# A change to a kernel

A Trainium2 kernel in Tile. Each change is traced through the code before it is run; then its result is given, and at the end why.

## The inputs

From the reference program:

~~~python
D_MODEL = 2048
BATCH = 1
SEQ = 256
DEPTH = 2
CTX_LEN = 256
GRID_W = 64
N_MIXERS = 3
RMS_EPS = 1e-6
F32 = jnp.float32
DN_DK = 128
DN_DV = 128
DN_HK = D_MODEL // 128
DN_HV = 2 * DN_HK
DN_QK = DN_HK * DN_DK
DN_VW = DN_HV * DN_DV
DN_CONV_CH = 2 * DN_QK + DN_VW
DN_CONV_K = 5
DN_CHUNK = 64
DN_PROJ = DN_CONV_CH + DN_VW + 4 * DN_HV
DA_DK = 128
DA_H = D_MODEL // (2 * DA_DK)
DA_QK = 2 * DA_H * DA_DK
DA_VW = DA_H * 2 * DA_DK
DA_PROJ = 2 * DA_QK + 2 * DA_VW
DA_BLOCK = 128
ROPE_THETA = 10000.0
NA_DH = 128
NA_H = D_MODEL // NA_DH
NA_W = NA_H * NA_DH
NA_PROJ = 4 * NA_W
NA_WR = 8
NA_WC = 16
kernel_name = 'hybrid_dit_deltanet_diffattn_natten'
_drawn_inputs = setup_inputs
def setup_inputs(seed: int = 0) -> dict:
    key = jax.random.key(seed)
    ks = iter(jax.random.split(key, 32))
    nrm = lambda shape, scale: jax.random.normal(next(ks), shape, F32) * scale
    n_dn = len(range(0, DEPTH, N_MIXERS))
    n_da = len(range(1, DEPTH, N_MIXERS))
    n_na = len(range(2, DEPTH, N_MIXERS))
    x = nrm((BATCH, SEQ, D_MODEL), 1.0)
    c = nrm((BATCH, D_MODEL), 1.0)
    ctx = nrm((BATCH, CTX_LEN, D_MODEL), 1.0)
    c_ctx = nrm((D_MODEL,), 1.0)
    norm_w = 1.0 + nrm((DEPTH, D_MODEL), 0.02)
    ada_w = nrm((DEPTH, D_MODEL, 3 * D_MODEL), D_MODEL ** -0.5)
    ada_b = nrm((DEPTH, 3 * D_MODEL), 0.02)
    dn_w_in = nrm((n_dn, D_MODEL, DN_PROJ), D_MODEL ** -0.5)
    dn_conv_w = nrm((n_dn, DN_CONV_CH, DN_CONV_K), DN_CONV_K ** -0.5)
    dn_a_log = jnp.log(jax.random.uniform(next(ks), (n_dn, 2, DN_HV), F32, 1.0, 16.0))
    dt = jnp.exp(jax.random.uniform(next(ks), (n_dn, 2, DN_HV), F32, math.log(1e-3), math.log(1e-1)))
    dn_dt_bias = dt + jnp.log(-jnp.expm1(-dt))
    dn_onorm_w = 1.0 + nrm((n_dn, DN_DV), 0.02)
    dn_w_out = nrm((n_dn, DN_VW, D_MODEL), DN_VW ** -0.5)
    da_w_in = nrm((n_da, D_MODEL, DA_PROJ), D_MODEL ** -0.5)
    da_lambda = nrm((n_da, 4, DA_DK), 0.1)
    da_subln_w = 1.0 + nrm((n_da, 2 * DA_DK), 0.02)
    da_w_out = nrm((n_da, DA_VW, D_MODEL), DA_VW ** -0.5)
    na_w_in = nrm((n_na, D_MODEL, NA_PROJ), D_MODEL ** -0.5)
    na_rpb = nrm((n_na, NA_H, 2 * NA_WR - 1, 2 * NA_WC - 1), 0.1)
    na_w_out = nrm((n_na, NA_W, D_MODEL), NA_W ** -0.5)
    final_norm_w = 1.0 + nrm((D_MODEL,), 0.02)
    return {'x': x, 'c': c, 'ctx': ctx, 'c_ctx': c_ctx,
            'norm_w': norm_w, 'ada_w': ada_w, 'ada_b': ada_b,
            'dn_w_in': dn_w_in, 'dn_conv_w': dn_conv_w, 'dn_a_log': dn_a_log, 'dn_dt_bias': dn_dt_bias,
            'dn_onorm_w': dn_onorm_w, 'dn_w_out': dn_w_out,
            'da_w_in': da_w_in, 'da_lambda': da_lambda, 'da_subln_w': da_subln_w, 'da_w_out': da_w_out,
            'na_w_in': na_w_in, 'na_rpb': na_rpb, 'na_w_out': na_w_out,
            'final_norm_w': final_norm_w}
def setup_inputs(seed=0):
    import zlib
    import numpy as np
    out = dict(_drawn_inputs(seed))
    spreads = {}
    factors = {'norm_w': 3.875,
     'dn_onorm_w': 5.545,
     'da_lambda': 7.695,
     'da_subln_w': 8.0,
     'final_norm_w': 2.876}
    for name, (base, spread) in spreads.items():
        noise = np.random.default_rng([zlib.crc32(name.encode()), seed]).standard_normal(out[name].shape)
        drawn = base * np.exp(spread * noise) if base else spread * noise
        out[name] = __import__('jax').numpy.asarray(drawn.astype(out[name].dtype))
    for name, factor in factors.items():
        out[name] = (out[name] * factor).astype(out[name].dtype)
    return out
~~~

## The kernel

This version passes the check below. Parts that the changes do not touch are left out, as marked.

~~~python
import math
from contextlib import ExitStack
import numpy as np
import concourse.bass as bass
import concourse.tile as tile
from concourse import mybir
from concourse._compat import with_exitstack
F32 = mybir.dt.float32
F32R = mybir.dt.float32r
F16 = mybir.dt.float16
BF16 = mybir.dt.bfloat16
AF = mybir.ActivationFunctionType
ALU = mybir.AluOpType
AX = mybir.AxisListType
PSUM = bass.MemoryType.PSUM
DRAM = bass.MemoryType.DRAM
P = 128
# ... lines 18 to 25 stand in the diff
C_ID, C_ONE, C_TRI, C_GA, C_MAIN = 0, 128, 256, 512, 1024
C_LV, C_COS, C_SIN, C_E16, C_END = 1024, 1920, 2176, 2432, 2688
def make_consts():
    c = np.zeros((P, C_END), np.float32)
    j = np.arange(P)[:, None]
    i = np.arange(P)[None, :]
# ... lines 32 to 35 left out
    ga = np.stack([j < i, j > i, j <= i, j >= i], 1)
    c[:, C_GA:C_GA + 4 * P] = np.where(ga, 0.0, -1e30).reshape(P, 4 * P)
# ... lines 38 to 41 left out
    c[:, C_E16:] = np.eye(16, dtype=np.float32).reshape(1, 256)
    t = np.arange(256)
    half = 64
    inv = (np.float32(10000.0) ** (-np.arange(0, half, 2, dtype=np.float32) / np.float32(half))).astype(np.float32)
    ar = (t // 64).astype(np.float32)[:, None] * inv
    ac = (t % 64).astype(np.float32)[:, None] * inv
    ang = np.concatenate([ar, ar, ac, ac], -1).astype(np.float64)
    c[:, C_COS:C_COS + 256] = np.cos(ang).T
    c[:, C_SIN:C_SIN + 256] = np.sin(ang).T * np.where(np.arange(P) % 64 < 32, 1.0, -1.0)[:, None]
    return c
@with_exitstack
def body(ctx, tc, D, d, out):
    nc = tc.nc
    KT = D // P
    G = KT
    HV = 2 * KT
    NB = 4 * HV
    DAH = KT // 2
    NU = 2 * HV
    def pool(name, bufs=1, space=None, side=None, **kw):
# ... lines 62 to 66 left out
    cst = ctx.enter_context(pool("cst"))
    dram = ctx.enter_context(pool("dram", space=DRAM))
    wp = ctx.enter_context(pool("wp", side="right"))
    def mm(o, l, r, start=True, stop=True):
        nc.tensor.matmul(o, l, r, start=start, stop=stop)
    cs = cst.tile([P, C_MAIN], F32, name="cs")
    nc.sync.dma_start(cs, d["consts"][:, :C_MAIN])
    ident = cs[:, C_ID:C_ID + P]
    ones = cs[:, C_ONE:C_ONE + P]
    gam = cs[:, C_GA:C_GA + 4 * P].rearrange("p (s d i) -> p s d i", s=2, d=2)
    mhalf = cst.tile([P, 8], F32, name="mhalf")
    nc.vector.memset(mhalf, -0.5)
    def rsqrt_small(o, i, n, mul, eps, tag="rs_t"):
        tmp = cst.tile([P, 8], F32, name=tag, tag=tag, bufs=2)
        nc.vector.tensor_scalar(tmp[:, :n], i, mul, eps, ALU.mult, ALU.add)
        nc.gpsimd.tensor_tensor(o, tmp[:, :n], mhalf[:, :n], ALU.pow)
    def load_small(name, shape, src, pl=None):
        t = (pl or cst).tile(shape, F32, name=name)
        nc.sync.dma_start(t, src)
        return t
# ... lines 87 to 96 stand in the diff
    nc.vector.tensor_tensor(abw, ab1, nw, ALU.mult)
    shv = [cst.tile([P, KT, 2], F32, name=f"shv{l}") for l in range(2)]
# ... lines 99 to 105 stand in the diff
    def ada_put(l, ct, ps, act=False):
        kind, k = divmod(ct, KT)
        o = (shv, scv, gtv)[kind][l][:, k, :]
        if act:
            sc, bi = (nw[:, l, k:k + 1], abw[:, l, k:k + 1]) if kind == 1 else (1.0, ab[:, l, ct:ct + 1])
            nc.scalar.activation(o, ps, AF.Identity, scale=sc, bias=bi)
        elif kind == 1:
# ... lines 113 to 173 stand in the diff
        e.tensor_tensor(lo, src, hi.bitcast(F32), ALU.subtract)
    dve_lo = [False]
    step_ = [256]
    def w_pieces(src, nm):
# ... lines 178 to 180 left out
        for q in range(n // sub):
            r = raw_tile(src[:, q * sub:(q + 1) * sub], f"{nm}r{q}")
            for e in range(0, sub, ss):
                hi, lo = (wp.tile([P, ss], F32R, tag=f"w{x}", name=f"{nm}{x}{q}{e}", bufs=3) for x in ("hi", "lo"))
                split(hi, lo, r[:, e:e + ss], "dve" if dve_lo[0] and q % 2 == 0 else "pool")
                yield q * sub + e, ss, hi, lo
    def rstd_rows(acc, ntok, ptile, dg):
        nt = ntok // P
        ps = ptile()
        for i in range(nt):
            mm(ps[:, i:i + 1], acc[:, i * P:(i + 1) * P], ones[:, 0:1])
        rt = cst.tile([P, 4], F32, name="rr_t", bufs=2)
        rsqrt_small(rt[:, :nt], ps[:, :nt], nt, 1.0 / D, EPS)
        nc.vector.tensor_tensor(dg[:, :nt], ident.unsqueeze(1).to_broadcast([P, nt, P]),
                                rt[:, :nt].unsqueeze(2).to_broadcast([P, nt, P]), ALU.mult)
# ... lines 196 to 198 left out
    def make_h(x, kt, rrow, l, hhi, hlo, tmp, eng):
        t = tmp.tile([P, T], F32, tag="mh", name=f"mh{l}_{kt}", bufs=2)
        for s, xs in enumerate(x):
            sl = slice(s * 256, (s + 1) * 256)
            eng.tensor_tensor(t[:, sl], xs, rrow[:, sl], ALU.mult)
            nc.scalar.activation(t[:, sl], t[:, sl], AF.Identity,
                                 bias=shv[l][:, kt, s:s + 1], scale=scv[l][:, kt, s:s + 1])
        nc.scalar.copy(hhi[:, kt, :], t)
# ... lines 207 to 213 stand in the diff
    hp = pool("hp", reuse_waits="tile")
    hpool = hp.__enter__()
    hhi = hpool.tile([P, KT, T], F32R, name="hhi")
    hlo = {}
    def hl(kt):
        if kt not in hlo:
            hlo[kt] = hpool.tile([P, T], F32R, tag="hlo", name=f"hlo{kt}", bufs=KT)
        return hlo[kt]
    psm_cm = pool("psm", space=PSUM, reuse_waits="tile")
    psm = psm_cm.__enter__()
    def pt_(tag, bufs):
        return psm.tile([P, T], F32, tag=tag, name=tag, bufs=bufs)
    pj = lambda: pt_("pj", 2)
    tr = lambda: pt_("tr", 1)
    iv = lambda: pt_("iv", 2)
    gq = lambda: pt_("gq", 1)
    def sb():
        return psm.tile([P, 2, 2, P], F32, tag="sb", name="sb", bufs=1)
    def so():
# ... lines 233 to 258 stand in the diff
        for kt in range(1, KT):
            sq = t0.tile([P, T], F32, tag="mh", name=f"sq{kt}", bufs=2)
            nc.scalar.activation(sq, xt[kt], AF.Square)
            nc.vector.tensor_tensor(acc0, acc0, sq, ALU.add)
        rrow0 = t0.tile([P, T], F32, name="rrow0")
        nc.scalar.copy(rrow0, rstd_rows(acc0, T, lambda: so().rearrange("p a b i -> p (a b i)"),
                                         t0.tile([P, 4, P], F32, name="rr_dg0")))
    SK = 2
    EARLY = [("ba", d["wba"], so()), ("k0", d["win"][0, 1], pj()), ("q0", d["win"][0, 0], pj()),
             ("v00", d["win"][0, 2], iv()), ("v01", d["win"][0, 3], iv())]
    if G > 1:
        EARLY.append(("k1", d["win"][1, 1], sb()))
    if NB < P:
        EARLY = EARLY[1:]
    early = {n: (ps if len(ps.shape) == 2 else ps.rearrange("p a b i -> p (a b i)")) for n, _, ps in EARLY}
    np_ = 0
# ... lines 275 to 288 stand in the diff
            w = SK * P
            r = t0.tile([P, w], F32, tag="er", name=f"e{n}r{k0}", bufs=4)
            nc.sync.dma_start(r, src[:, k0 * P:k0 * P + w])
            hi = t0.tile([P, w], F32R, tag="eh", name=f"e{n}h{k0}", bufs=8)
            lo = t0.tile([P, w], F32R, tag="el", name=f"e{n}l{k0}", bufs=8)
            split(hi, lo, r)
            for k in range(SK):
                kt, ks = k0 + k, slice(k * P, (k + 1) * P)
                ps = early[n]
# ... lines 298 to 305 stand in the diff
    e16 = cst.tile([P, 16, 16], F32, name="e16")
    nc.sync.dma_start(e16, d["consts"][:, C_E16:].rearrange("p (j i) -> p j i", j=16))
    fw = load_small("fw", [P, KT], d["fw"])
    onw = load_small("onw", [P, 1], d["onw"])
    sw = load_small("sw", [P, 2], d["sw"])
    lam = load_small("lam", [P, 4], d["lam"])
    onw_h = cst.tile([P, 1], F32, name="onw_h")
    nc.vector.tensor_scalar(onw_h, onw, 0.5, None, ALU.mult)
    sw_h = cst.tile([P, 2], F32, name="sw_h")
    nc.vector.tensor_scalar(sw_h, sw, 0.5 * (1.0 - LAM_INIT), None, ALU.mult)
    def project(src, nm, rhs_hi, rhs_lo, n=T, ps=None, done=None):
        if done in early:
            return early[done]
        if ps is None:
            ps = pj()
        for off, step, hi, lo in w_pieces(src, nm):
# ... lines 322 to 328 left out
    dl_cm = pool("dl", side="right", reuse_waits="tile")
    dl = dl_cm.__enter__()
    zt = dl.tile([P, 1024], F16, name="zt", tag="m16", bufs=4)
    nc.vector.memset(zt, 0.0)
    full = lambda a: a.rearrange("u (j i) -> j u i", i=P)[:P]
    diag = lambda a: bass.AP(tensor=a[:].tensor, offset=a[:].offset, ap=[[16 * P + 16, 64], [P, 16], [1, 16]])
    for i in range(2):
# ... lines 336 to 342 stand in the diff
    eg = dl.tile([P, NCH, 2, HV], F32, name="eg")
    kd = dl.tile([P, NCH, 2, HV], F32, name="kd")
    egl = dl.tile([P, NCH, 2, HV], F32, name="egl")
    def gates():
        class t1:
            @staticmethod
            def tile(shape, dt, name, tag, bufs=2):
                return dl.tile(shape, dt, name="gt_" + name, tag=tag, bufs=dict(at=3, x=1, cy=1, jk=1, y=1, grm=1, gra=1).get(tag, bufs))
        if NB < P:
# ... lines 352 to 354 left out
            nc.vector.tensor_copy(z[:, :, :NB], rb[:, :KT * NB].rearrange("p (k c) -> p k c", c=NB))
# ... lines 356 to 368 left out
        pt = gq()
        for c in range(NCH):
            nc.tensor.transpose(pt[:, c * P:(c + 1) * P], baT[:, c * P:(c + 1) * P], ident)
        ba = t1.tile([P, NCH, 2, 2, HV], F32, name="ba", tag="at")
        nc.vector.tensor_copy(ba.rearrange("p c d k h -> p c (d k h)"),
                              pt.rearrange("p (c x) -> p c x", c=NCH)[:, :, :NB])
        sh = [P, NCH, 2, HV]
        n = NCH * 2 * HV
# ... lines 377 to 381 left out
        wide = lambda a: a.unsqueeze(1).to_broadcast(sh)
        nc.vector.tensor_tensor(t, ba[:, :, :, 1, :], wide(adt[:, 1]), ALU.add)
        nc.scalar.activation(e, t, AF.Abs)
        nc.scalar.activation(e, e, AF.Exp, scale=-1.0)
        nc.vector.tensor_scalar(u, e, 2.0, None, ALU.add)
# ... lines 387 to 390 left out
        for k in (15, 13, 11, 9, 7, 5, 3):
            nc.vector.scalar_tensor_tensor(fl(w), fl(w), 2.0 / k, fl(e), ALU.add, ALU.mult)
        nc.vector.scalar_tensor_tensor(fl(w), fl(w), 2.0, fl(u), ALU.add, ALU.mult)
        nc.vector.scalar_tensor_tensor(fl(w), fl(t), 0.0, fl(w), ALU.max, ALU.add)
        ea = t1.tile([P, 2, HV], F32, name="ea", tag="jk", bufs=1)
        nc.scalar.activation(ea, adt[:, 0], AF.Exp)
# ... lines 397 to 405 left out
        for c in range(NCH):
            p3 = (gq, sp)[c % 2]()
            for dd in range(2):
                mm(p3[:HV, dd * P:(dd + 1) * P], g[:, c, dd, :], cs[:, C_TRI + dd * P:C_TRI + (dd + 1) * P])
            r = t1.tile([HV, 2, P], F32, name="gr", tag="y", bufs=1)
            nc.scalar.copy(r.rearrange("p d i -> p (d i)"), p3[:HV, :2 * P])
            nc.sync.dma_start(gc_d[c].rearrange("(d h) i -> h d i", d=2), r)
        nc.vector.tensor_copy(t, ba[:, :, :, 0, :])
        nc.scalar.activation(e, t, AF.Exp, scale=-1.0)
        nc.vector.tensor_scalar(e, e, 1.0, None, ALU.add)
# ... lines 416 to 424 left out
    def conv_silu(ps, ci, nm):
        y = dl.tile([P, 2, 256], F32, tag="cy", name=f"cy{nm}", bufs=1)
        pv = ps.rearrange("p (s t) -> p s t", s=2)
        w = lambda k: convw[:, ci, k:k + 1]
        nc.scalar.activation(y, pv, AF.Copy, scale=w(2))
        for k in (0, 1, 3, 4):
# ... lines 431 to 433 left out
            nc.vector.scalar_tensor_tensor(y[:, :, ys], pv[:, :, xs], w(k), y[:, :, ys], ALU.mult, ALU.add)
        yf = y.rearrange("p s t -> p (s t)")
        th = dl.tile([P, T], F32, tag="th", name=f"th{nm}", bufs=2)
        nc.scalar.activation(th, yf, AF.Tanh, scale=0.5)
        return yf, th
    def silu2(o, th, y):
        nc.vector.scalar_tensor_tensor(o, th, 1.0, y, ALU.add, ALU.mult)
# ... lines 441 to 443 left out
    class Res:
        def __init__(self, n):
            self.free = n
# ... lines 447 to 449 left out
    res = {k: Res(n) for k, n in dict(pj=2, th=2, kT=3, qT=3, v=3, sz0=2,
                                      sz1=2, gq=1, m=4, uf=8, at=3).items()}
    class Drive:
# ... lines 453 to 455 left out
        def add(self, prio, gen, lat=0.0):
            self.live.append([prio, self.now + lat, gen, None])
        def set(self, *k, lat=0.0):
            ev(*k).at = self.now + lat
        def ok(self, x):
# ... lines 461 to 463 left out
            if isinstance(w, tuple):
                return res[w[0]].free >= w[1]
            return x[1] <= self.now
        def step(self, x):
            if isinstance(x[3], tuple):
                res[x[3][0]].free -= x[3][1]
# ... lines 470 to 473 left out
            elif isinstance(r, Event) or isinstance(r[0], str):
# ... lines 475 to 489 left out
    dr = Drive()
    LX = 1.8
    def free(k, n=1, lat=0.0):
        if lat:
            dr.add(0, later(k, n), lat)
        else:
            res[k].free += n
# ... lines 497 to 500 left out
    def post_k(g, ps):
        nm = f"g{g}k"
        yield ("th", 1)
        y, th = conv_silu(ps, KT + g, nm)
# ... lines 505 to 516 left out
        jk = dl.tile([P, P], F32, tag="jk", name=f"jk{g}", bufs=1)
# ... lines 518 to 531 left out
    def post_q(g, ps):
        nm = f"g{g}q"
# ... lines 534 to 536 left out
        rq = dl.tile([P, 4], F32, tag="rq", name=f"rq{g}", bufs=3)
        y, th = conv_silu(ps, g, nm)
# ... lines 539 to 558 left out
        th = dl.tile([P, T], F32, tag="th", name=f"zth{g}{h}", bufs=2)
        nc.scalar.activation(th, ps, AF.Tanh, scale=0.5)
# ... lines 561 to 573 left out
        y, th = conv_silu(ps, 2 * KT + 2 * g + h, f"g{g}v{h}")
# ... lines 575 to 588 left out
    def filler():
# ... lines 590 to 592 left out
        for kind, g in seq:
# ... lines 594 to 596 left out
            nm = f"g{g}{kind}"
# ... lines 598 to 634 left out
    def block_inv(g, half, m16):
        par = half
        nm = f"{g}{half}"
# ... lines 638 to 640 left out
        X = dl.tile([64, 16, 16], F32, tag="bX", name=f"bX{nm}", bufs=1)
        Y = dl.tile([64, 16, 16], F32, tag="bY", name=f"bY{nm}", bufs=1)
        pr = dl.tile([64, 16, 16], F32, tag="bP", name=f"bP{nm}", bufs=1)
# ... lines 644 to 658 left out
    def stream_m():
        for g in range(G):
            yield ev("kT", g)
            kT = sts[g]["kT"]
            for half in range(2):
# ... lines 664 to 668 left out
                nm = f"{g}{half}"
# ... lines 670 to 689 left out
    def stream_lev(p):
        yield ev("conv", 0, "v0")
        yield ev("conv", 0, "v1")
        for g in range(G):
            for half in range(2):
# ... lines 695 to 709 left out
                for n in range(4, 7):
# ... lines 711 to 717 left out
                    pu = iv()
                    for u in range(4):
                        mm(pu[:, u * P:(u + 1) * P], R[:, u], U[:, u])
                    if last:
                        uf = dl.tile([P, 4, P], F16, tag="uf", name=f"uf{g}{c}", bufs=8)
                        nc.scalar.copy(uf, quad(pu))
                        st.setdefault("uf", {})[c] = uf
                        yield 0.22, 1.5 * LX
                        dr.set("uf", g, c)
                    else:
                        U2 = t16("U")
                        pt = iv()
# ... lines 730 to 732 left out
                        nc.scalar.copy(Tm, quad(pt))
                        nc.scalar.copy(U, quad(pu))
                        yield 0.43, 30 / 10
    def stream_at():
        for g in range(G):
# ... lines 738 to 741 left out
            for half in range(2):
                yield ("at", 2)
                yield ("gq", 1)
                pg = gq()
# ... lines 746 to 751 left out
                    at = dl.tile([P, 4, P], F32, tag="at", name=f"at{g}{c}", bufs=3)
                    scaled(at, gr, pg[:, k * P:(k + 1) * P], g, c)
                    st["at"][c] = at
                dr.set("at", g, half, lat=8.0 * LX)
                free("gq", 1, 14)
                yield 0.44, 8.0 * LX
    def stream_b():
        if "k1" in early:
            yield ev("conv", 1, "k")
        for g in range(G):
# ... lines 762 to 765 left out
            for half in range(2):
# ... lines 767 to 771 left out
                free("m")
                free("uf", 2)
                free("v")
                free("at", 2)
                dr.add(2, chain_fin(g, half, O))
            free("kT")
            free("qT")
    def steps_b(g, t, half, st, S, O):
# ... lines 780 to 789 left out
        if t < 3:
            kx = vec("kx")
            for dd in range(2):
                nc.gpsimd.tensor_tensor(kx[:, dd], ktok[:, cd[dd]].unsqueeze(1).to_broadcast([P, 2, P]),
                                        kd[:, cd[dd], dd, 2 * g:2 * g + 2].unsqueeze(2).to_broadcast([P, 2, P]),
# ... lines 795 to 806 left out
        nc.scalar.copy(fl(yb), fl(y))
        if t > 0:
# ... lines 809 to 811 left out
            for dd, h in DH:
                c = cd[dd] % 2
                if t == 2:
                    nc.scalar.activation(O[:, c, h], o1[:, c, h], AF.Copy, scale=col(eg, dd, h))
                else:
                    nc.vector.scalar_tensor_tensor(O[:, c, h], o1[:, c, h], col(eg, dd, h), O[:, c, h],
                                                   ALU.mult, ALU.add)
# ... lines 819 to 825 left out
        nc.scalar.copy(fl(x0), fl(b))
# ... lines 827 to 838 left out
        nc.vector.tensor_tensor(fl(x), fl(x0), fl(b), ALU.add)
# ... lines 840 to 852 left out
        at = st["at"]
# ... lines 854 to 856 left out
        if t == 0:
            nc.scalar.copy(fl(O), fl(o0))
# ... lines 859 to 861 left out
    def chain_fin(g, half, O):
        c0 = 2 * half
        st = sts[g]
        yield ev("rq", g)
        for h in range(2):
# ... lines 867 to 873 stand in the diff
                                     accum_out=ss[:, c, h:h + 1])
        f = dl.tile([P, 2, 2], F32, tag="f", name=f"f{g}{c0}", bufs=2)
        rsqrt_small(f.rearrange("p a b -> p (a b)"), ss.rearrange("p a b -> p (a b)"), 4, 1.0 / P, EPS, "rs_f")
        nc.vector.tensor_tensor(f, f, rq[:, c0:c0 + 2].unsqueeze(2).to_broadcast([P, 2, 2]), ALU.mult)
        for c in range(2):
            for h in range(2):
                nc.scalar.activation(O[:, c, h], O[:, c, h], AF.Copy, scale=f[:, c, h:h + 1])
        yield 0.0, 18
        pt = so()
        for c in range(2):
            for h in range(2):
                nc.tensor.transpose(pt[:, h, c], O[:, c, h], ident)
        for h in range(2):
            sl = slice(c0 * P, (c0 + 2) * P)
            nc.vector.scalar_tensor_tensor(sz[h][:, sl], pt[:, h].rearrange("p c i -> p (c i)"), onw_h[:, 0:1],
                                           sz[h][:, sl], ALU.mult, ALU.mult)
        yield 0.87, 1.0
        if half == 1:
# ... lines 892 to 917 stand in the diff
    HH = HV // 2
    ya_cm = pool("ya")
    ya = ya_cm.__enter__()
    class Heads:
        def __init__(self, lo):
            self.lo, self.got = lo, {}
        def __getitem__(self, i):
            if i not in self.got:
                rs = raw_tile(yd[self.lo + i], f"yr{self.lo + i}")
                hi, l = (ya.tile([P, T], F32R, tag=f"y{x}{i}", name=f"y{x}{self.lo + i}") for x in "hl")
                split(hi, l, rs, "dve")
                self.got[i] = hi, l
            return self.got[i]
    def wout_tile(ps, src, nm, ys, n, first, last):
        cnt = 0
        tot = src.shape[1] // P
        for off, step, hi, lo in w_pieces(src, nm):
# ... lines 935 to 945 left out
    for ct in range(KT):
        ps = pj()
        wout_tile(ps, d["wout"][0, ct], f"woA{ct}", yA, T, True, True)
        x = dl.tile([P, T], F32, tag="th", name=f"xb{ct}", bufs=2)
        nc.sync.dma_start(x, d["xT"][:, ct, :])
        for s in range(2):
# ... lines 952 to 958 stand in the diff
    xl = xlp.tile([P, KT, 256], F32, name="xl")
    xc_cm = pool("xcp", side="right")
    xcp = xc_cm.__enter__()
    xc = xcp.tile([P, KT, 256], F32, name="xc")
    acc1 = xcp.tile([P, T], F32, name="acc1")
    yB = Heads(HH)
    for ct in range(KT):
        nc.sync.dma_start(xc[:, ct], xs_d[ct, :, 0:256])
        nc.sync.dma_start(xl[:, ct], xs_d[ct, :, 256:512])
        ps = pj()
        wout_tile(ps, d["wout"][1, ct], f"woB{ct}", yB, T, True, True)
        for s, xx in enumerate((xc, xl)):
            sl = slice(s * 256, (s + 1) * 256)
            nc.vector.scalar_tensor_tensor(xx[:, ct], ps[:, sl], gtv[0][:, ct, s:s + 1], xx[:, ct], ALU.mult, ALU.add)
            if ct == 0:
                nc.scalar.activation(acc1[:, sl], xx[:, ct], AF.Square)
            else:
# ... lines 976 to 982 stand in the diff
    h2 = h2_cm.__enter__()
    hhi2 = h2.tile([P, KT, T], F32R, name="hhi2")
    hlo2 = h2.tile([P, KT, T], F32R, name="hlo2")
    hal = lambda kt: hlo2[:, kt, :]
    rrow1 = xcp.tile([P, T], F32, name="rrow1")
    nc.scalar.copy(rrow1, rstd_rows(acc1, T, tr, xcp.tile([P, 4, P], F32, name="rr_dg1")))
    for kt in range(KT):
# ... lines 990 to 996 left out
    def pl(tag, bufs):
        return psl.tile([P, T], F32, tag=tag, name=tag, bufs=bufs)
    plm = pl("sm", 1)
    lp = cst.tile([P, 2], F32, name="lp")
# ... lines 1001 to 1003 left out
    le = cst.tile([P, 2], F32, name="le")
    nc.scalar.activation(le, plm[:, :2], AF.Exp)
    nlam = cst.tile([P, 1], F32, name="nlam")
# ... lines 1007 to 1018 left out
    def rope(ps, sl, nm):
        o = l1.tile([P, 256], F32, tag="ro", name=f"ro{nm}", bufs=2)
        tt = l1.tile([P, 256], F32, tag="rt", name=f"rt{nm}", bufs=2)
# ... lines 1022 to 1025 left out
        nc.vector.tensor_tensor(o, o, tt, ALU.add)
# ... lines 1027 to 1031 left out
    def pair(shape, tag, nm, bufs):
        return [l1.tile(shape, F32R, tag=tag + x, name=nm + x, bufs=bufs) for x in "hl"]
    for p in range(NP_):
        v = pair([P, 4, 512], "lv", f"lv{p}", 1)
        pvs = [pl("pj", 4) for _ in range(4)]
# ... lines 1037 to 1041 left out
                    mm(pvs[tt], hhi2[:, kt, ts_], hi, kt == 0, False)
                    mm(pvs[tt], hhi2[:, kt, ts_], lo, False, False)
                    mm(pvs[tt], hlo2[:, kt, ts_], hi, False, kt == KT - 1)
        for tt in range(4):
# ... lines 1046 to 1052 stand in the diff
                ps = project(d["daw"][1, 2 * dh + j], f"dk{dh}{j}", hah, hal, T, pl("pj", 4))
                kh, kl = pair([P, T], "kT", f"kT{dh}{j}", 2)
                split(kh[:, 0:256], kl[:, 0:256], ps[:, 0:256], "dve")
                split(kh[:, 256:512], kl[:, 256:512], rope(ps, slice(256, 512), f"k{dh}{j}"), "dve")
                kT.append((kh, kl))
            for j in range(2):
                ps = project(d["daw"][0, 2 * dh + j], f"dq{dh}{j}", hlh, hll, 256, pl("pj", 4))
                qT.append(pair([P, 256], "qT", f"qT{dh}{j}", 3))
                split(*qT[j], rope(ps, slice(0, 256), f"q{dh}{j}"), "dve")
            for j in range(2):
                ps = project(d["daw"][2, 2 * dh + j], f"dg{dh}{j}", hlh, hll, 256, pl("pj", 4))
                th = l1.tile([P, 256], F32, tag="lth", name=f"lth{dh}{j}", bufs=2)
                nc.scalar.activation(th, ps[:, :256], AF.Tanh, scale=0.5)
                nc.vector.scalar_tensor_tensor(sg[:, j], th, 1.0, ps[:, :256], ALU.add, ALU.mult)
            on = []
            for qt in range(2):
                es = l1.tile([P, 2], F32, tag="es", name=f"es{dh}{qt}", bufs=2)
                pe = []
                for j in range(2):
                    pS = pl("at", 3)
                    mm3(pS, [x[:, qt * P:(qt + 1) * P] for x in qT[j]], kT[j])
                    mx = l1.tile([P, 1], F32, tag="mx", name=f"mx{dh}{qt}{j}", bufs=2)
                    nc.vector.tensor_reduce(mx, pS, AX.X, ALU.max)
                    nc.vector.tensor_scalar(mx, mx, -(P ** -0.5), None, ALU.mult)
                    e = l1.tile([P, T], F32, tag="pe", name=f"pe{dh}{qt}{j}", bufs=3)
                    nc.scalar.activation(e, pS, AF.Exp, bias=mx, scale=P ** -0.5, accum_out=es[:, j:j + 1])
                    pe.append(e)
                rc = l1.tile([P, 2], F32, tag="rc", name=f"rc{dh}{qt}", bufs=2)
                nc.vector.reciprocal(rc, es)
                nc.vector.tensor_tensor(rc[:, 1:2], rc[:, 1:2], nlam, ALU.mult)
                nc.scalar.activation(pe[1], pe[1], AF.Copy, scale=rc[:, 1:2])
                nc.vector.scalar_tensor_tensor(pe[0], pe[0], rc[:, 0:1], pe[1], ALU.mult, ALU.add)
                pT = pl("at", 3)
                for kk in range(4):
                    nc.tensor.transpose(pT[:, kk * P:(kk + 1) * P], pe[0][:, kk * P:(kk + 1) * P], ident)
                aT = pair([P, T], "aT", f"aT{dh}{qt}", 1)
                split(*aT, pT, "dve")
                po = pl("at", 3)
# ... lines 1091 to 1093 left out
                jk = l1.tile([P, 256], F32, tag="ljk", name=f"ljk{dh}{qt}", bufs=1)
                ss = l1.tile([P, 1], F32, tag="lss", name=f"lss{dh}{qt}", bufs=2)
                nc.scalar.activation(jk, po[:, :256], AF.Square, accum_out=ss)
                f = l1.tile([P, 1], F32, tag="lf", name=f"lf{dh}{qt}", bufs=2)
                rsqrt_small(f, ss, 1, 1.0 / 256, 1e-5)
                o = l1.tile([P, 256], F32, tag="lo", name=f"lo{dh}{qt}", bufs=2)
                nc.scalar.activation(o, po[:, :256], AF.Copy, scale=f)
                on.append(o)
            pT = pl("at", 3).rearrange("p (j q i) -> p j q i", j=2, q=2)
            for qt in range(2):
                for j in range(2):
                    nc.tensor.transpose(pT[:, j, qt], on[qt][:, j * P:(j + 1) * P], ident)
            for j in range(2):
                y = l1.tile([P, 256], F32, tag="ly", name=f"ly{dh}{j}", bufs=2)
                nc.vector.scalar_tensor_tensor(y, pT[:, j].rearrange("p q i -> p (q i)"), sw_h[:, j:j + 1], sg[:, j],
                                               ALU.mult, ALU.mult)
                split(yh2[:, 2 * dh + j], yl2[:, 2 * dh + j], y, "dve")
    ys = [(yh2[:, k], yl2[:, k]) for k in range(KT)]
    accf = l1.tile([P, 256], F32, name="accf")
    for ct in range(KT):
        ps = pl("pj", 4)
        wout_tile(ps, d["dawo"][ct], f"dwo{ct}", ys, 256, True, True)
        nc.vector.scalar_tensor_tensor(xl[:, ct], ps[:, :256], gtv[1][:, ct, 1:2], xl[:, ct], ALU.mult, ALU.add)
        if ct == 0:
            nc.scalar.activation(accf, xl[:, ct], AF.Square)
        else:
            sq = l1.tile([P, 256], F32, tag="lth", name=f"sqf{ct}", bufs=2)
            nc.scalar.activation(sq, xl[:, ct], AF.Square)
            nc.vector.tensor_tensor(accf, accf, sq, ALU.add)
        nc.vector.tensor_scalar(xl[:, ct], xl[:, ct], fw[:, ct:ct + 1], None, ALU.mult)
    rrf = l1.tile([P, 256], F32, name="rrf")
    nc.scalar.copy(rrf, rstd_rows(accf, 256, lambda: pl("sm", 1),
                                  l1.tile([P, 4, P], F32, tag="pe", name="rr_dg2", bufs=3)))
    OQ = max(1, KT // 8)
    for i, q in enumerate(range(0, KT, OQ)):
        eng = nc.gpsimd if i % 3 == 1 else nc.vector
        xo = xl[:, q:q + OQ]
        eng.tensor_tensor(xo, xo, rrf.unsqueeze(1).to_broadcast([P, OQ, 256]), ALU.mult)
# ... lines 1132 to 1136 left out
def layout(inp):
    c_ = np.ascontiguousarray
    x = inp["x"][0]
    D = x.shape[1]
    KT = D // P
    HV = 2 * KT
    a = {}
# ... lines 1144 to 1150 stand in the diff
    a["convw"] = c_(inp["dn_conv_w"][0].reshape(4 * KT, P, 5).transpose(1, 0, 2))
    a["onw"] = c_(inp["dn_onorm_w"][0].reshape(P, 1))
    a["sw"] = c_(inp["da_subln_w"][0].reshape(2, P).T)
    a["lam"] = c_(inp["da_lambda"][0].T)
    a["adt"] = c_(np.stack([inp["dn_a_log"][0], inp["dn_dt_bias"][0]], 0).reshape(1, 4 * HV))
# ... lines 1156 to 1168 stand in the diff
    for g in range(KT):
        for i, n in enumerate((g, KT + g, 2 * KT + 2 * g, 2 * KT + 2 * g + 1, 4 * KT + 2 * g, 4 * KT + 2 * g + 1)):
            win[g, i] = t[n]
    a["win"] = win
    a["wba"] = c_(wi[:, 6 * D:].reshape(KT, P, 4 * HV).transpose(1, 0, 2).reshape(P, KT * 4 * HV))
    wo = inp["dn_w_out"][0]
    a["wout"] = np.stack([wtiles(wo[:D]), wtiles(wo[D:])], 0)
    dw = inp["da_w_in"][0]
    a["daw"] = np.stack([wtiles(dw[:, i * D:(i + 1) * D]) for i in (0, 1, 3)], 0)
    dv = dw[:, 2 * D:3 * D]
    a["dav"] = c_(dv.reshape(KT // 4, 4, P, D // 512, 512).transpose(3, 0, 2, 1, 4).reshape(D // 512, KT // 4, P, 2048))
    a["dawo"] = wtiles(inp["da_w_out"][0])
    a["consts"] = make_consts()
    return a, D
def build(nc, arrays, D):
    d = {n: nc.dram_tensor(f"in_{n}_dram", a.shape, mybir.dt.from_np(a.dtype), kind="ExternalInput").ap()
         for n, a in arrays.items()}
    out = nc.dram_tensor("out_0_dram", (P, D // P, 256), F32, kind="ExternalOutput").ap()
    with tile.TileContext(nc, schedule_with_timeline_sim=True) as tc:
        body(tc, D, d, out)
def kernel(**inputs):
    import concourse.bacc as bacc
    from concourse.bass_utils import run_bass_kernel_spmd
    inp = {k: np.asarray(v) for k, v in inputs.items()}
    arrays, D = layout(inp)
    nc = bacc.Bacc("TRN2", target_bir_lowering=False, num_devices=1)
    build(nc, arrays, D)
    r = run_bass_kernel_spmd(nc, [{f"in_{n}_dram": a for n, a in arrays.items()}], core_ids=[0])
    o = r.results[0]["out_0_dram"]
    return np.ascontiguousarray(o.transpose(1, 0, 2).reshape(D, 256).T)[None]
~~~

## The check

Each version is built for the chip and then run in the instruction-level simulator with its race detector on. The run must end, and the outputs must be finite and agree with the reference within bounds. A version can fail by a data race, a semaphore race, a deadlock, NaN or inf, wrong values, a read of memory that it has not written, or a refusal by the build. The simulator fills memory that was never written with NaN and refuses most reads of bytes that still belong to an earlier tile. Tile gives a tile its slot at its first write; tiles of one tag take their slots in the order in which the code first writes them, while other ready work may be reordered; a deadlock over slots is found when the kernel is built.

## Change 1, to the kernel above

~~~diff
--- before.py
+++ after.py
@@ -18,8 +18,6 @@
 T = 512
 NCH = 4
 US = 129 * P
-def ada_engine(kp, kind, KT):
-    return "PPDDPDDDPDDPDDDP"[(2 * kp + kind) * 16 // KT]
 EPS = 1e-6
 LAM_INIT = 0.8 - 0.6 * math.exp(-0.3)
 ORDER = ((0, 1, 2, 3), (1, 0, 3, 2))
@@ -87,10 +85,14 @@
     cT = load_small("cT", [P, KT, 2], d["cT"])
     nw = load_small("nw", [P, 2, KT], d["nw"])
     ab = load_small("ab", [P, 2, 3 * KT], d["ab"])
-    sc2 = cst.tile([P, KT, 2], F32, name="sc2")
-    nc.scalar.activation(sc2, cT, AF.Tanh, scale=0.5)
-    nc.vector.scalar_tensor_tensor(sc2, sc2, 1.0, cT, ALU.add, ALU.mult)
-    nc.vector.tensor_scalar(sc2, sc2, 0.5, None, ALU.mult)
+    sc2 = cst.tile([P, KT, 32], F32, name="sc2")
+    nc.vector.memset(sc2, 0.0)
+    cth = cst.tile([P, KT, 2], F32, name="cth")
+    nc.scalar.activation(cth, cT, AF.Tanh, scale=0.5)
+    nc.vector.scalar_tensor_tensor(cth, cth, 1.0, cT, ALU.add, ALU.mult)
+    nc.vector.tensor_scalar(sc2[:, :, 0:2], cth, 0.5, None, ALU.mult)
+    sel4 = cst.tile([P, 2], F32, name="sel4")
+    nc.vector.tensor_reduce(sel4, ident.rearrange("p (j s) -> p s j", s=32)[:, :2, :], AX.X, ALU.add)
     ab1 = cst.tile([P, 2, KT], F32, name="ab1")
     nc.vector.tensor_scalar(ab1, ab[:, :, KT:2 * KT], 1.0, None, ALU.add)
     abw = cst.tile([P, 2, KT], F32, name="abw")
@@ -99,7 +101,7 @@
     scv = [cst.tile([P, KT, 2], F32, name=f"scv{l}") for l in range(2)]
     gtv = [cst.tile([P, KT, 2], F32, name=f"gtv{l}") for l in range(2)]
     def raw_tile(src, nm):
-        r = wp.tile([P, 512], F32, tag="raw", name=nm, bufs=4)
+        r = wp.tile([P, 512], F32, tag="raw", name=nm, bufs=3)
         n = src.shape[1]
         nc.sync.dma_start(r[:, :n], src)
         return r
@@ -113,61 +115,24 @@
             nc.vector.tensor_scalar(o, ps, ab1[:, l, k:k + 1], nw[:, l, k:k + 1], ALU.add, ALU.mult)
         else:
             nc.vector.tensor_scalar(o, ps, ab[:, l, ct:ct + 1], None, ALU.add)
-    NK = min(1024, D)
-    NQ = D // NK
-    def ada_part(l, ct, q, cr, acc, NK):
-        r = wp.tile([P, NK], F32, tag="ra", name=f"aw{l}_{ct}_{q}", bufs=2)
-        nc.sync.dma_start(r, d["adaw"][l, ct, :, q * NK:(q + 1) * NK])
-        for s in range(2):
-            pr = wp.tile([P, NK], F32, tag="rp", name=f"rp{l}_{ct}_{q}{s}", bufs=1)
-            nc.gpsimd.tensor_tensor(pr, r, cr[:, s], ALU.mult)
-            nc.scalar.activation(pr, pr, AF.Copy, accum_out=acc[:, s, q:q + 1])
-    def ada_fin(l, ct, acc):
-        m = cst.tile([P, 2], F32, name=f"am{l}_{ct}", tag="am", bufs=2)
-        nc.vector.tensor_reduce(m, acc, AX.X, ALU.add)
-        ada_put(l, ct, m)
-    def ada_row(l, ct, crow):
-        acc = cst.tile([P, 2, NQ], F32, name=f"aa{l}_{ct}", tag="aa", bufs=5)
-        r = t0.tile([P, D], F32, tag="ar", name=f"ar{ct}", bufs=6)
-        nc.sync.dma_start(r, d["adaw"][l, ct])
-        for q in range(NQ):
-            rq = r[:, q * NK:(q + 1) * NK]
-            for s in range(2):
-                a, cr = acc[:, s, q:q + 1], crow[:, s, q]
-                jk = t0.tile([P, NK], BF16, name=f"aj{l}_{ct}_{q}{s}", tag="aj", bufs=1)
-                nc.vector.tensor_tensor_reduce(jk, rq, cr, 1.0, 0.0, ALU.mult, ALU.add, a)
-        ada_fin(l, ct, acc)
-    def ada_late(lcs):
-        for _ in ada_pieces(lcs):
-            pass
-    def ada_pieces(lcs):
-        NK = 256
-        NQ = D // NK
-        accs = {lc: cst.tile([P, 2, NQ], F32, name=f"al{lc[0]}_{lc[1]}", tag="al", bufs=5) for lc in lcs}
-        for q in range(NQ):
-            yield
-            cr = wp.tile([P, 2, NK], F32, name=f"cr{lcs[0]}{q}", tag="cr", bufs=2)
-            for s in range(2):
-                nc.sync.dma_start(cr[:, s], sc_d[s:s + 1, q * NK:(q + 1) * NK].to_broadcast([P, NK]))
-            for lc in lcs:
-                ada_part(*lc, q, cr, accs[lc], NK)
-        for lc in lcs:
-            ada_fin(*lc, accs[lc])
-    def ada_pair(kp, kind, ps):
-        HK = KT // 2
+    def ada_load(l, pr, pl, tag, bufs):
+        W = 8 * P
+        for q in range(2 * D // W):
+            r = pl.tile([P, W], F32, tag=tag, name=f"ar{l}_{pr}{q}", bufs=bufs)
+            o = q * W % D
+            nc.sync.dma_start(r, d["adaw"][l, pr, q * W // D, :, o:o + W])
+            for k in range(W // 256):
+                yield r[:, k * 256:(k + 1) * 256]
+    def ada_pair(l, pr, rs, ps, pl):
+        for kt, r in enumerate(rs):
+            j = 32 * (kt % 4)
+            mm(ps[j:j + 32, :256], sc2[:, kt, :], r, kt < 4, kt >= KT - 4)
+        row = pl.tile([P, 256], F32, tag="arow", name=f"arow{l}_{pr}", bufs=1)
+        nc.scalar.copy(row, ps[:, :256])
         for hf in range(2):
-            ct = kind * KT + 2 * kp + hf
-            r = t0.tile([P, D], F32, tag="ar", name=f"ar{ct}", bufs=6)
-            nc.sync.dma_start(r, d["adaw"][0, ct])
-            for k in range(HK):
-                mm(ps[:2, :256], sc2[:, hf * HK + k, :], r[:, k * 256:(k + 1) * 256],
-                   hf + k == 0, hf == 1 and k == HK - 1)
-        row = t0.tile([2, 256], F32, tag="arow", name=f"arow{kp}{kind}", bufs=2)
-        nc.scalar.copy(row, ps[:2, :256])
+            mm(ps[:, 256 + 2 * hf:258 + 2 * hf], row[:, hf * P:(hf + 1) * P], sel4)
         for hf in range(2):
-            nc.tensor.transpose(ps[:, 256 + 2 * hf:258 + 2 * hf], row[:, hf * P:(hf + 1) * P], ident[:2, :2])
-        for hf in range(2):
-            ada_put(0, kind * KT + 2 * kp + hf, ps[:, 256 + 2 * hf:258 + 2 * hf], True)
+            ada_put(l, 2 * pr + hf, ps[:, 256 + 2 * hf:258 + 2 * hf], True)
     def split(hi, lo, src, lo_eng="pool"):
         nc.scalar.copy(hi, src)
         e = nc.gpsimd if lo_eng == "pool" else nc.vector
@@ -207,7 +172,6 @@
         nc.vector.tensor_tensor(hlo(kt), t, hhi[:, kt, :].bitcast(F32), ALU.subtract)
     yd = dram.tile([HV, P, T], F32, name="yd")
     xs_d = dram.tile([KT, P, T], F32, name="xs_d")
-    sc_d = dram.tile([2, D], F32, name="sc_d")
     mb_d = [dram.tile([8, US], F16, name=f"mb_d{i}") for i in range(2)]
     tu_d = [[dram.tile([8, US], F16, name=f"tu_d{i}{j}") for j in range(2)] for i in range(2)]
     gc_d = dram.tile([NCH, NU, P], F32, name="gc_d")
@@ -233,26 +197,12 @@
         return psm.tile([P, 2, 2, P], F32, tag="so", name="so", bufs=1)
     t0_cm = pool("t0")
     t0 = t0_cm.__enter__()
-    rc = t0.tile([2, D], F32, tag="ar", name="rc", bufs=6)
-    nc.sync.dma_start(rc, d["crow"])
-    crow = t0.tile([P, 2, NQ, NK], F32, name="crow")
-    crf = crow.rearrange("p s q k -> p s (q k)")
+    HKT = KT // 2
     with tc.high_priority():
-        ada_pair(0, 0, gq())
         xt = [hpool.tile([P, T], F32, tag="hlo", name=f"xt{kt}", bufs=KT) for kt in range(KT)]
+        ada_pair(0, 0, ada_load(0, 0, t0, "ar", 12), gq(), t0)
         for kt in range(KT):
             nc.sync.dma_start(xt[kt], d["xT"][:, kt])
-        sel = t0.tile([2, 2, P], F32, name="sel")
-        nc.vector.tensor_scalar(sel, ident[:2, :2].unsqueeze(2).to_broadcast([2, 2, P]), 0.5, None, ALU.mult)
-        for w in range(0, D, 512):
-            cw = rc[:, w:w + 512]
-            cth = t0.tile([2, 512], F32, tag="mh", name=f"cth{w}", bufs=2)
-            nc.scalar.activation(cth, cw, AF.Tanh, scale=0.5)
-            nc.vector.scalar_tensor_tensor(cw, cth, 1.0, cw, ALU.add, ALU.mult)
-            for s_ in range(2):
-                pc = (pj, iv)[s_]()
-                mm(pc, sel[:, s_], cw)
-                nc.scalar.copy(crf[:, s_, w:w + 512], pc)
     with tc.high_priority():
         acc0 = t0.tile([P, T], F32, name="acc0")
         nc.scalar.activation(acc0, xt[0], AF.Square)
@@ -275,14 +225,10 @@
     for k0 in range(0, KT, SK):
         with tc.high_priority():
             for kind in range(2):
-                if k0 + kind == 0:
-                    np_ += 1
-                elif ada_engine(k0 // 2, kind, KT) == "P":
-                    ada_pair(k0 // 2, kind, (gq, tr)[np_ % 2]())
-                    np_ += 1
-                else:
-                    for kt in range(k0, k0 + 2):
-                        ada_row(0, kind * KT + kt, crow)
+                if k0 + kind:
+                    pr = kind * HKT + k0 // 2
+                    ada_pair(0, pr, ada_load(0, pr, t0, "ar", 12), (gq, tr)[np_ % 2](), t0)
+                np_ += 1
             for kt in range(k0, k0 + 2):
                 make_h((xt[kt][:, 0:256], xt[kt][:, 256:512]), kt, rrow0, 0, hhi, hl, t0, nc.gpsimd)
         for n, src, _ in EARLY:
@@ -298,8 +244,6 @@
                 mm(ps, hi[:, ks], hhi[:, kt, :], kt == 0, False)
                 mm(ps, hi[:, ks], hl(kt), False, False)
                 mm(ps, lo[:, ks], hhi[:, kt, :], False, kt == KT - 1)
-    tc.keep_in_program_order(nc.scalar.dma_start(sc_d.rearrange("s k -> (s k)").unsqueeze(0),
-                                                 crow[0:1].rearrange("p s q k -> p (s q k)")))
     t0_cm.__exit__(None, None, None)
     lv = cst.tile([P, 3, P], F32, name="lv")
     nc.sync.dma_start(lv, d["consts"][:, C_LV + 4 * P:C_LV + 7 * P].rearrange("p (l i) -> p l i", l=3))
@@ -336,7 +280,8 @@
         for j in range(2):
             nc.sync.dma_start(full(tu_d[i][j]), zt.rearrange("p (u i) -> p u i", u=8))
     convw = load_small("convw", [P, 4 * KT, 5], d["convw"], dl)
-    adt = load_small("adt", [P, 2, 2, HV], d["adt"].to_broadcast([P, NB]).rearrange("p (k d h) -> p k d h", k=2, d=2), dl)
+    adt = dl.tile([P, 2, 2, HV], F32, name="adt", tag="jk", bufs=1)
+    nc.sync.dma_start(adt, d["adt"].to_broadcast([P, NB]).rearrange("p (k d h) -> p k d h", k=2, d=2))
     hh = lambda kt: hhi[:, kt, :]
     beta = dl.tile([P, NCH, 2, HV], F32, name="beta")
     gct = dl.tile([P, NCH, 2, HV], F32, name="gct")
@@ -867,7 +812,7 @@
             yield ev("sz", g, h)
         rq, sz = st["rq"], st["sz"]
         ss = dl.tile([P, 2, 2], F32, tag="ss", name=f"ss{g}{c0}", bufs=2)
-        jk = dl.tile([P, P], F32, tag="jko", name=f"jko{g}{c0}", bufs=1)
+        jk = dl.tile([P, P], F32, tag="jk", name=f"jko{g}{c0}", bufs=1)
         for c in range(2):
             for h in range(2):
                 nc.scalar.activation(jk, O[:, c, h], AF.Square, scale=rq[:, c0 + c:c0 + c + 1],
@@ -892,26 +837,19 @@
             for h in range(2):
                 nc.sync.dma_start(yd[2 * g + h], sz[h])
                 free(f"sz{h}")
-    def stream_ada(lcs, dt):
-        for i in range(0, len(lcs), 4):
-            for _ in ada_pieces(lcs[i:i + 4]):
-                yield 0.0, dt
-    NM_ = 24 * KT // 16
-    late = [(0, ct) for ct in range(2 * KT, 3 * KT)] + [(1, ct) for ct in range(2 * KT)]
-    late, late_w = late[:NM_], late[NM_:]
-    late_1 = [(1, ct) for ct in range(2 * KT, 3 * KT)]
-    def spread(lcs, i, n, b):
-        bs = [lcs[k:k + b] for k in range(0, len(lcs), b)]
-        for k, x in enumerate(bs):
-            if k * n // len(bs) == i:
-                ada_late(x)
+    def stream_ada():
+        for l, pr in [(0, 2 * HKT + i) for i in range(HKT)] + [(1, i) for i in range(3 * HKT)]:
+            yield ("gq", 1)
+            ada_pair(l, pr, ada_load(l, pr, dl, "ar", 2), gq(), dl)
+            free("gq", 1, 6)
+            yield 2.5, 25.0
     sts = {g: {} for g in range(G)}
     dr.add(1, stream_b())
     for p in range(2):
         dr.add(1.5, stream_lev(p))
     dr.add(5, stream_at())
     dr.add(6, stream_m())
-    dr.add(7, stream_ada(late, 30), 60.0)
+    dr.add(3, stream_ada(), 60.0)
     dr.add(9, filler())
     dr.run()
     hp.__exit__(None, None, None)
@@ -952,7 +890,6 @@
             sl = slice(s * 256, (s + 1) * 256)
             nc.vector.scalar_tensor_tensor(x[:, sl], ps[:, sl], gtv[0][:, ct, s:s + 1], x[:, sl], ALU.mult, ALU.add)
         nc.sync.dma_start(xs_d[ct], x)
-        spread(late_w, ct, 2 * KT - 4, 4)
     dl_cm.__exit__(None, None, None)
     xl_cm = pool("xlp", side="right")
     xlp = xl_cm.__enter__()
@@ -976,7 +913,6 @@
                 sq = xcp.tile([P, 256], F32, tag="sq1", name=f"sq{ct}{s}", bufs=2)
                 nc.scalar.activation(sq, xx[:, ct], AF.Square)
                 nc.vector.tensor_tensor(acc1[:, sl], acc1[:, sl], sq, ALU.add)
-        spread(late_w, KT + ct, 2 * KT - 4, 4)
     ya_cm.__exit__(None, None, None)
     step_[0] = 512
     h2_cm = pool("h2")
@@ -1046,7 +982,6 @@
             split(v[0][:, tt], v[1][:, tt], pvs[tt], "dve")
         for hd in range(2):
             dh = 2 * p + hd
-            spread(late_1, dh, KT // 2, 4)
             qT, kT = [], []
             sg = l1.tile([P, 2, 256], F32, tag="sg", name=f"sg{dh}", bufs=2)
             for j in range(2):
@@ -1144,7 +1079,6 @@
     xa = np.concatenate([inp["ctx"][0], x], 0)
     a["xT"] = c_(xa.T.reshape(KT, P, T).transpose(1, 0, 2))
     a["cT"] = c_(np.stack([inp["c_ctx"], inp["c"][0]], 1).reshape(KT, P, 2).transpose(1, 0, 2))
-    a["crow"] = c_(np.stack([inp["c_ctx"], inp["c"][0]], 0))
     a["nw"] = c_(inp["norm_w"].reshape(2, KT, P).transpose(2, 0, 1))
     a["ab"] = c_(inp["ada_b"].reshape(2, 3 * KT, P).transpose(2, 0, 1))
     a["fw"] = c_(inp["final_norm_w"].reshape(KT, P).T)
@@ -1156,13 +1090,8 @@
     def wtiles(w):
         k, n = w.shape
         return c_(w.reshape(k // P, P, n // P, P).transpose(2, 1, 0, 3).reshape(n // P, P, k))
-    a["adaw"] = np.stack([w.T.reshape(3 * KT, P, D) for w in inp["ada_w"]], 0)
-    t = inp["ada_w"][0].reshape(2, KT // 2, P, 3 * KT // 2, 2 * P).transpose(3, 0, 2, 1, 4).reshape(3 * KT // 2, 2, P, D)
-    for kp in range(KT // 2):
-        for kind in range(2):
-            if ada_engine(kp, kind, KT) == "P":
-                c0 = kind * KT + 2 * kp
-                a["adaw"][0, c0:c0 + 2] = t[c0 // 2]
+    a["adaw"] = np.stack([w.reshape(2, KT // 2, P, 3 * KT // 2, 2 * P).transpose(3, 0, 2, 1, 4)
+                          .reshape(3 * KT // 2, 2, P, D) for w in inp["ada_w"]], 0)
     wi = inp["dn_w_in"][0]
     t = wtiles(wi[:, :6 * D])
     win = np.empty((KT, 6, P, D), np.float32)
~~~

### Trace

1. The hunks, in order.
- `ada_engine` goes.
- `sc2` becomes [128,16,32], zeroed, columns 0:2 filled from new `cth`; new `sel4` [128,2].
- Tag `raw`: 4 to 3 slots.
- The Vector/GpSimd ada path goes; new `ada_load` (tag `ar`, [128,1024]) and `ada_pair` (column-tiled matmuls into `ps`, tag `arow`, `sel4` matmul).
- DRAM tile `sc_d` goes.
- `rc`, `crow`, `sel` go; first `ada_pair` on `gq()`, `ar` with 12 slots in `t0`.
- All early pairs use `ada_pair` on `gq`/`tr`.
- The store to `sc_d` goes.
- `adt` moves to tag `jk` in `dl`, one slot.
- The `jko` tile moves to tag `jk`.
- `stream_ada` runs 32 pairs on `gq()`, `ar` with 2 slots in `dl`; `spread` goes.
- Three `spread` calls go.
- Layout: `crow` goes; `adaw` becomes [2,24,2,128,2048].

2. `sc2` and `sel4`. The memset covers all of `sc2`; columns 0:2 get 0.5·(tanh(c/2)+1)·c = silu(c). `ident` viewed `"p (j s) -> p s j"` with s=32, cut to s<2 and summed over j gives `sel4[p,s]` = 1 when p%32 == s. `ident` is loaded with `cs` beforehand. All operands are fp32 in SBUF, the tanh on ScalarE and the rest on VectorE, which is legal.

3. `ada_load` with D=2048, W=1024: q runs 0..3, `o` = 0, 1024, 0, 1024, half index `q*W//D` = 0, 0, 1, 1. Each tile yields four slices of 256, 16 in all. The layout puts ada_w row (hf·8+k)·128+p, column pr·256+c at `[pr, hf, p, k*256+c]`. Slice n is therefore kt = n: q=1, k=3 gives kt 7; q=3, k=3 gives kt 15. This matches `sc2[:, kt, :]`.

4. Accumulation flags. `j = 32*(kt%4)`; start for kt 0..3, stop for kt 12..15. Does a start clear another group's bits? The Trainium skill, "PSUM — Partial Sum Buffer", states that a first matmul clears bits over the bank only in the quadrants it writes, and that groups in different quadrants of one bank are independent. With M=32, kt 0, 4, 8, 12 use partitions 0–31 and kt 3, 7, 11, 15 use 96–127. Each quadrant has one start, on its first matmul. These are column tiles on one row range, which may share a bank. Output starts 0/32/64/96 are the legal tile positions.

5. Reduction. All 128 partitions of `ps[:, :256]` are written, rows 2..31 of each quadrant with zeros from the zero columns of `sc2`, so `nc.scalar.copy(row, ps[:, :256])` reads only written data. `mm(ps[:, 256+2hf:258+2hf], row[:, hf*P:(hf+1)*P], sel4)` yields out[c,s] = sum of row[32j+s, c] over j, the full contraction. Both matmuls are single start/stop groups; the second start clears bits, not data, so columns 256:258 survive for `ada_put`. Column tile ct = 2·pr+hf agrees with step 3.

6. Coverage. Early: (0,0), then `pr = kind*8 + k0//2`, giving pr 0..15 and ct 0..31 of layer 0; at k0=14, pr 7 and 15 give ct 14, 15, 30, 31, used by `make_h` for kt 14, 15. The stream covers layer 0 pr 16..23 (gates) and layer 1 pr 0..23. All are emitted inside `dr.run()`, ahead of the `woA` loop that reads `gtv[0]`. The `act=True` branch indexes by `l`, and for kind 2 takes `ab[:, l, ct]` with scale 1.0; kind 1 gives nw·ps + (ab+1)·nw. Nothing else printed used `sc_d` or `crow`.

7. `ar` with two slots in `dl`. The generator is lazy: load q, four matmuls, load q+1. Tile q=2 needs tile q=0 released, whose readers precede it. `arow` with one slot is released by the two `sel4` matmuls of the same pair. The resource `gq` is claimed before `gq()` and the whole pair is emitted without a yield, so no other stream holds the bank in between. `gates()` takes `gq()` on printed lines and makes no resource claim.

8. `adt` on tag `jk`. The passing code already has, in `gates()`, `ea = t1.tile([P, 2, HV], F32, name="ea", tag="jk", bufs=1)`, and `t1.tile` forwards to `dl.tile(..., tag=tag, bufs=dict(... jk=1 ...))`. So `ea` lives in pool `dl`, tag `jk`, one slot. The change adds `adt = dl.tile([P, 2, 2, HV], F32, name="adt", tag="jk", bufs=1)` to the same pool and tag. Can both hold a slot when needed?
- `adt` is first written by `nc.sync.dma_start(adt, ...)`, before `gates()`; it takes the single slot.
- `adt` is read by `tensor_tensor(t, ba[..., 1, :], wide(adt[:, 1]), ALU.add)` and by `nc.scalar.activation(ea, adt[:, 0], AF.Exp)`.
- The second of these is the first write of `ea`, directly after its `tile()` call. It needs the slot for `ea`.
- The slot is released only after every accessor of `adt` has finished, and that same activation is one of them.
The activation waits for the release of `adt`, and the release waits for the activation. No reordering breaks this, since one instruction is on both sides. Before the change `adt` had its own tag through `load_small`. The call of `gates()` is not printed, but it is the only printed writer path for the gate values and the only printed reader of `adt`. This is a slot deadlock, found at build.

9. `jko` on tag `jk`. It is written by four Square activations within one uninterrupted stretch of `chain_fin` and has no printed reader. The uses of `jk{g}` in `post_k` are left out. Any trouble there comes after `gates()`, later than step 8.

10. `raw` with three slots. `w_pieces` splits each raw tile fully before taking the next, and `Heads` does the same, so one live tile suffices on the printed lines.

11. Space. `t0`: `ar` is 12×4 KiB = 48 KiB, equal to the former 6×8 KiB; `crow` (16 KiB) and `aj` go, `arow` is 1 KiB; `cst` gains about 1.9 KiB for `sc2`. In the later phase `dl` gains 8 KiB of `ar` and 1 KiB of `arow` and loses `jko` and `adt` (1 KiB together), while `wp` loses `ra`, `rp`, `cr` and one `raw` slot: 2 + 1 + 4 + 2 = 9 KiB. The net growth is about 1 KiB; the total cannot be formed. PSUM tags are unchanged.

12. Removed waits. The dropped `sc_d` store and `spread` calls ordered only their own tiles; Tile regenerates the rest from tile accesses.

13. Weighing. The arithmetic of the new ada path closes in steps 2 to 6. Step 8 is certain on every schedule and is met while the kernel is scheduled, before any simulation. A lack of SBUF space or a refusal of the fp32 column-tiled matmul is possible but not shown by any printed line. The forecast is a deadlock over the single `jk` slot, reported by the build.

Verdict before the run: it deadlocks (chance of passing: 4 in 100).

### Result

The version deadlocked.

~~~text
DeadlockException: Deadlock detected!
Tile bY01_2210 (needed by I-2215, InstTensorCopy from kernel.py::592) is waiting for a slot of tag 'bY' of pool 'dl' (bufs=1); all of that tag's slots are held by bY00_1905.
Tile ar0_162_2110 (needed by I-2111, InstDMACopy from kernel.py::123) is waiting for a slot of tag 'ar' of pool 'dl' (bufs=2); all of that tag's slots are held by ar0_160_2098, ar0_161_2104.
Tile gt_ea_1475 (needed by I-1476, InstActivation from kernel.py::341) is waiting for a slot of tag 'jk' of pool 'dl' (bufs=1); all of that tag's slots are held by adt_1438.
Tile tr_1578 (needed by I-1579, InstMatmult from kernel.py::69) is waiting for a slot of tag 'tr' (without tag= or offset=, a tile's tag is its name) of pool 'psm' (bufs=1); all of that tag's slots are held by tr_1550.
Tile cyg0v1_1587 (needed by I-1588, InstActivation from kernel.py::374) is waiting for a slot of tag 'cy' of pool 'dl' (bufs=1); all of that tag's slots are held by cyg0v0_1569.
Tile thg0v0_1575 (needed by I-1576, InstActivation from kernel.py::382) is waiting for a slot of tag 'th' of pool 'dl' (bufs=2); all of that tag's slots are held by gt_t_1455, thg0q_1542.
Tile pj_1837 (needed by I-1844, InstMatmult from kernel.py::69) is waiting for a slot of tag 'pj' (without tag= or offset=, a tile's tag is its name) of pool 'psm' (bufs=2); all of that tag's slots are held by pj_1596, pj_1736.
Tile g1qhi1256_1980 (needed by I-1982, InstTensorCopy from kernel.py::137) is waiting for a slot of tag 'whi' of pool 'wp' (bufs=3); all of that tag's slots are held by g1qhi00_1840, g1qhi0256_1854, g1qhi10_1970.
Tile g1v0r0_2035 (needed by I-2036, InstDMACopy from kernel.py::106) is waiting for a slot of tag 'raw' of pool 'wp' (bufs=3); all of that tag's slots are held by g1qr1_1968, g1qr2_1990, g1qr3_2012.
If the tiles on a line above must be live at the same time, raise bufs= for their tag or give some of them another tag.
  line 1124, in kernel: build(nc, arrays, D)
[cut]
~~~

## Trying a fix

Step 8 found this fault: gt_ea_1475, needed by the activation I-1476, waits for the one 'jk' slot in 'dl', held by adt_1438, which I-1476 reads. The two need separate slots. Tag 'ar' lends ea one without space, since its first stream tiles (from 2098) come later.

~~~diff
--- before.py
+++ after.py
@@ -338,5 +338,5 @@
         nc.vector.scalar_tensor_tensor(fl(w), fl(w), 2.0, fl(u), ALU.add, ALU.mult)
         nc.vector.scalar_tensor_tensor(fl(w), fl(t), 0.0, fl(w), ALU.max, ALU.add)
-        ea = t1.tile([P, 2, HV], F32, name="ea", tag="jk", bufs=1)
+        ea = t1.tile([P, 2, HV], F32, name="ea", tag="ar", bufs=2)
         nc.scalar.activation(ea, adt[:, 0], AF.Exp)
         nc.vector.tensor_scalar(ea, ea, -1.0, None, ALU.mult)
~~~

The Exp activation now reads `adt` from `jk` and writes `ea` into `ar`, so its slot no longer depends on its own completion. The 256-byte `ea` fits a 4 KiB slot and is used in `gates()` before the ada stream, so no space is added. The other waits in the message probably follow from this one. The SBUF total, `jko` on `jk` and the column-tiled matmuls remain untested, but a pass is more likely than not. Chance of passing: 71 in 100.

The patched version passed the check.

The run confirms that separate slots for `adt` and `ea` cure the fault; the patched version was not run on a chip. The sharing of `jk` by `adt` and `jko` stays. An `ar` slot now waits for the release of `ea`, whose readers after the printed `nc.vector.tensor_scalar(ea, ea, -1.0, None, ALU.mult)` are left out, so "used in `gates()` before the ada stream" rests on the message's numbering. Moving `adt` to another existing tag of `dl` is another place to mend.

## Why change 1 failed

The deciding rule comes from the check's description: a tile gets its slot at its first write, so an instruction that reads one tile of a one-slot tag and first writes another of it can be met on no schedule. In the kernel before the change the same `ea` lines were safe because `load_small` gave `adt` its own tag, its name. The other stalled tiles were likely behind this cycle.

On a chip. The build stops while the instructions are being ordered, so no program exists and nothing reaches a chip.

The trace in hindsight. Step 8 decided it. Step 11's counts for `wp` and `dl` hold, but its sum leaves out what `cst` loses with `aa`, `al` and `am`, about 0.4 KiB, and gains with `cth`, about 0.1 KiB; the net growth is nearer 0.6 KiB before padding. Steps 7, 8 (the call of `gates()`) and 9 rested on left-out lines. The patched version, differing from the failing one only in the tag and `bufs` of `ea`, passed, so the space, the column-tiled fp32 matmul, `jko` on `jk` and `raw` with three slots together met the check; no run tested any of them alone.

To carry over. When a tile is moved onto an existing tag with one slot, list every other tile of that tag in the same pool, including those made through wrappers. Of any two of them, check that the one first written later is not first written by an instruction that uses the earlier one, or on which a later use of the earlier one depends.
